# A change to a kernel

A Trainium2 kernel in Tile. Each change is traced through the code before it is run; then its result is given, and at the end why.

## The inputs

From the reference program:

~~~python
D_MODEL = 1024
BATCH = 1
SEQ = 512
DEPTH = 2
CHUNK = 64
N_MIXERS = 2
N_GDN = (DEPTH + 1) // 2
N_HGRN = DEPTH // 2
EPS = 1e-6
GDN_HEADS = 8
GDN_HEAD_DIM = D_MODEL // GDN_HEADS
GDN_KEY_WIDTH = GDN_HEADS * GDN_HEAD_DIM
GDN_VAL_WIDTH = GDN_HEADS * GDN_HEAD_DIM
GDN_CONV_WIDTH = 2 * GDN_KEY_WIDTH + GDN_VAL_WIDTH
GDN_IN_WIDTH = GDN_CONV_WIDTH + GDN_VAL_WIDTH + 2 * GDN_HEADS
CONV_K = 4
HGRN_FORGET_DIM = 128
HGRN_HEADS = D_MODEL // HGRN_FORGET_DIM
HGRN_VALUE_DIM = D_MODEL // HGRN_HEADS
HGRN_WIDTH = HGRN_HEADS * HGRN_FORGET_DIM
HGRN_IN_WIDTH = 4 * HGRN_WIDTH
SUB = 16
N_SUB = CHUNK // SUB
MLP_HIDDEN = 4 * D_MODEL
kernel_name = "hybrid_gdn_hgrn2_stream_encoder"
_drawn_inputs = setup_inputs
def setup_inputs(seed: int = 0) -> dict:
    key = jax.random.key(seed)
    ks = jax.random.split(key, 17)
    f32 = jnp.float32
    nrm = lambda kk, shape: jax.random.normal(kk, shape, f32)
    x = nrm(ks[0], (BATCH, SEQ, D_MODEL))
    gdn_w_in = nrm(ks[1], (N_GDN, D_MODEL, GDN_IN_WIDTH)) * D_MODEL ** -0.5
    gdn_conv = nrm(ks[2], (N_GDN, CONV_K, GDN_CONV_WIDTH)) * CONV_K ** -0.5
    gdn_a_log = jnp.log(jax.random.uniform(ks[3], (N_GDN, GDN_HEADS), f32, 1.0, 16.0))
    dt = jnp.exp(jax.random.uniform(ks[4], (N_GDN, GDN_HEADS), f32, math.log(1e-3), math.log(1e-1)))
    gdn_dt_bias = dt + jnp.log(-jnp.expm1(-dt))
    gdn_onorm = 1.0 + 0.02 * nrm(ks[5], (N_GDN, GDN_HEAD_DIM))
    gdn_w_out = nrm(ks[6], (N_GDN, GDN_VAL_WIDTH, D_MODEL)) * GDN_VAL_WIDTH ** -0.5
    hgrn_w_in = nrm(ks[7], (N_HGRN, D_MODEL, HGRN_IN_WIDTH)) * D_MODEL ** -0.5
    hgrn_lb_logits = 0.1 * nrm(ks[8], (DEPTH, HGRN_WIDTH))
    hgrn_gnorm = 1.0 + 0.02 * nrm(ks[9], (N_HGRN, HGRN_WIDTH))
    hgrn_w_out = nrm(ks[10], (N_HGRN, HGRN_WIDTH, D_MODEL)) * HGRN_WIDTH ** -0.5
    norm_mix = 1.0 + 0.02 * nrm(ks[11], (DEPTH, D_MODEL))
    norm_mlp = 1.0 + 0.02 * nrm(ks[12], (DEPTH, D_MODEL))
    mlp_w_up = nrm(ks[13], (DEPTH, D_MODEL, MLP_HIDDEN)) * D_MODEL ** -0.5
    mlp_w_down = nrm(ks[14], (DEPTH, MLP_HIDDEN, D_MODEL)) * MLP_HIDDEN ** -0.5
    norm_final = 1.0 + 0.02 * nrm(ks[15], (D_MODEL,))
    return {"x": x, "gdn_w_in": gdn_w_in, "gdn_conv": gdn_conv, "gdn_a_log": gdn_a_log,
            "gdn_dt_bias": gdn_dt_bias, "gdn_onorm": gdn_onorm, "gdn_w_out": gdn_w_out,
            "hgrn_w_in": hgrn_w_in, "hgrn_lb_logits": hgrn_lb_logits, "hgrn_gnorm": hgrn_gnorm,
            "hgrn_w_out": hgrn_w_out, "norm_mix": norm_mix, "norm_mlp": norm_mlp,
            "mlp_w_up": mlp_w_up, "mlp_w_down": mlp_w_down, "norm_final": norm_final}
def setup_inputs(seed=0):
    import zlib
    import numpy as np
    out = dict(_drawn_inputs(seed))
    spreads = {}
    factors = {'gdn_onorm': 3.995,
     'hgrn_lb_logits': 8.0,
     'hgrn_gnorm': 24.632,
     'norm_final': 8.168,
     'norm_mlp': 4.097}
    for name, (base, spread) in spreads.items():
        noise = np.random.default_rng([zlib.crc32(name.encode()), seed]).standard_normal(out[name].shape)
        drawn = base * np.exp(spread * noise) if base else spread * noise
        out[name] = __import__('jax').numpy.asarray(drawn.astype(out[name].dtype))
    for name, factor in factors.items():
        out[name] = (out[name] * factor).astype(out[name].dtype)
    return out
~~~

## The kernel

This version passes the check below.

~~~python
import math
from contextlib import ExitStack
from itertools import chain
import numpy as np
import concourse.bacc as bacc
import concourse.bass as bass
import concourse.tile as tile
from concourse import mybir
from concourse.bass_utils import run_bass_kernel_spmd
F32 = mybir.dt.float32
F32R = mybir.dt.float32r
U8 = mybir.dt.uint8
AF = mybir.ActivationFunctionType
ALU = mybir.AluOpType
PSUM = bass.MemoryType.PSUM
T, D, HID, NH, P = 512, 1024, 4096, 8, 128
NB = D // P
B = 32
MIX = {"ma": 2, "mb": 3}
NC = T // P
EPS = 1e-6
WARM = 2
LEVELS = (1, 2, 4, 8, 16)
HLEVELS = (2, 4, 8, 16, 32)
GATES = ((), (), (), (), (0,), (), (1,), (), (2,), (3,))
class Net:
    def __init__(self, tc, ctx, a):
        self.tc, self.nc, self.a = tc, tc.nc, a
        pool = lambda name, bufs=1, **kw: ctx.enter_context(tc.tile_pool(name=name, bufs=bufs, **kw))
        self.cp = pool("const")
        self.hp = pool("resid")
        self.wp = pool("weights")
        self.sp = pool("work")
        self.pj = pool("proj_psum", 3, space=PSUM)
        self.mx = pool("mix_psum", 1, space=PSUM)
        self.n = 0
        self.last_switch, self.since_switch = None, []
    def name(self, s):
        self.n += 1
        return f"{s}_{self.n}"
    def const(self, key, shape, dt=F32):
        t = self.cp.tile(shape, dt, tag=key, name=key)
        self.nc.sync.dma_start(out=t, in_=self.a[key])
        return t
    def mask(self, key, shape):
        m = self.cp.tile(shape, U8, tag=key, name=key)
        t = self.work("gate", shape, bufs=2)
        self.nc.sync.dma_start(out=t, in_=self.a[key])
        self.nc.gpsimd.tensor_copy(out=m, in_=t)
        return m
    def work(self, tag, shape=None, dt=F32, bufs=1):
        return self.sp.tile(shape or [P, T], dt, tag=tag, bufs=bufs, name=self.name(tag))
    def mix(self, name, shape=None, tag="ma"):
        return self.mx.tile(shape or [P, T], F32, tag=tag, bufs=MIX[tag], name=self.name(name))
    def acc(self, shape=None):
        return self.pj.tile(shape or [P, T], F32, tag="pj", name=self.name("pj"))
    def after(self, i, prev):
        self.tc.add_manual_dep(
            i.ins, prev.ins.name,
            mybir.DependencyInfo(mybir.DependencyClass.NoSync, mybir.DependencyReason.DATA),
            reason="table order")
    def act(self, out, in_, func, **kw):
        i = self.nc.scalar.activation(out=out, in_=in_, func=func, **kw)
        self.after(i, self.last_switch)
        self.since_switch.append(i)
        return i
    def table(self, name):
        i = self.nc.scalar.preload_act_table_set(name)
        for p in self.since_switch or ([self.last_switch] if self.last_switch else []):
            self.after(i, p)
        self.last_switch, self.since_switch = i, []
    def weight_tiles(self):
        tile = lambda tag, dt, bufs: self.wp.tile([P, NB, 256], dt, tag=tag, bufs=bufs, name=self.name(tag))
        return tile("raw", F32, 2), tile("whi", F32R, 3), tile("wlo", F32R, 3)
    def weights(self, src, hi_eng=("s", "s"), lo_eng=("g", "v")):
        raw, hi, lo = self.weight_tiles()
        self.nc.sync.dma_start(out=raw, in_=src)
        for i in (0, 1):
            self.split_weights(raw, hi, lo, slice(4 * i, 4 * i + 4), hi_eng[i], lo_eng[i])
        return hi, lo
    def split_weights(self, raw, hi, lo, k, hi_eng, lo_eng):
        nc = self.nc
        if hi_eng == "s":
            nc.scalar.copy(out=hi[:, k], in_=raw[:, k])
        else:
            nc.vector.tensor_copy(out=hi[:, k], in_=raw[:, k])
        e = nc.gpsimd if lo_eng == "g" else nc.vector
        e.tensor_tensor(out=lo[:, k], in0=raw[:, k], in1=hi[:, k].bitcast(F32), op=ALU.subtract)
    def project(self, blocks, y, tokens=slice(0, T)):
        n, mm = tokens.stop - tokens.start, self.nc.tensor.matmul
        out = [self.acc([P, n]) if i < 3 else self.mix("pj", [P, n], tag="mb") for i in range(len(blocks))]
        for k in range(NB):
            yh, yl = (t[:, tokens] for t in y[k])
            for o, ((hi, lo), b) in zip(out, blocks):
                c = slice(b * P, (b + 1) * P)
                mm(o, lhsT=hi[:, k, c], rhs=yh, start=(k == 0), stop=False)
                mm(o, lhsT=hi[:, k, c], rhs=yl, start=False, stop=False)
                mm(o, lhsT=lo[:, k, c], rhs=yh, start=False, stop=(k == NB - 1))
        return out
    def stream(self, src, y, first=None, wide=0, tokens=slice(0, T)):
        n = src.shape[0]
        if wide:
            first = first or [self.weights(src[i]) for i in range(wide)]
            yield from self.project([(w, b) for w in first for b in (0, 1)], y, tokens)
        for i in range(wide, n):
            w = self.weights(src[i])
            for b in (0, 1):
                yield self.project([(w, b)], y, tokens)[0]
    def rsqrt(self, x, tag, n=NC):
        nc = self.nc
        y = self.work(tag + "y", [P, n])
        t = self.work(tag + "t", [P, n])
        r = self.work(tag + "r", [P, n], bufs=2)
        self.act(y, x, AF.Ln)
        self.act(y, y, AF.Exp, scale=-0.5)
        nc.vector.tensor_tensor(out=t, in0=y, in1=y, op=ALU.mult)
        nc.vector.tensor_tensor(out=t, in0=t, in1=x, op=ALU.mult)
        nc.vector.tensor_scalar(out=t, in0=t, scalar1=-0.5, scalar2=1.5, op0=ALU.mult, op1=ALU.add)
        nc.vector.tensor_tensor(out=r, in0=y, in1=t, op=ALU.mult)
        return r
    def square_into(self, first, src, eng="g"):
        nc = self.nc
        if first:
            self.sq = self.work("sqacc")
            nc.gpsimd.tensor_tensor(out=self.sq, in0=src, in1=src, op=ALU.mult)
        else:
            t = self.work("z", bufs=3)
            nc.scalar.activation(out=t, in_=src, func=AF.Square)
            e = nc.gpsimd if eng == "g" else nc.vector
            e.tensor_tensor(out=self.sq, in0=self.sq, in1=t, op=ALU.add)
    def rstd(self, square=False, add=EPS):
        nc = self.nc
        ps = self.mix("ps")
        for c in range(NC):
            nc.tensor.matmul(ps[:, c:c + 1], lhsT=self.sq[:, c * P:(c + 1) * P], rhs=self.ones[:, 0:1],
                             start=True, stop=True)
        x = self.work("rsx", [P, NC])
        nc.vector.tensor_scalar(out=x, in0=ps[:, 0:NC], scalar1=1.0 / D, scalar2=add,
                                op0=ALU.mult, op1=ALU.add)
        if square:
            r = self.work("rsq", [P, NC], bufs=2)
            nc.vector.reciprocal(out=r, in_=x)
        else:
            r = self.rsqrt(x, "rs")
        pb = self.mix("pb")
        for c in range(NC):
            nc.tensor.matmul(pb[:, c * P:(c + 1) * P], lhsT=r[:, c:c + 1].to_broadcast([P, P]),
                             rhs=self.ident, start=True, stop=True)
        rb = self.work("rB", bufs=2)
        nc.scalar.copy(out=rb, in_=pb)
        return r, rb
    def split_norm(self, c, wcol):
        nc = self.nc
        yh = self.hp.tile([P, T], F32R, tag=f"yh{c}", name=self.name("yh"))
        yl = self.hp.tile([P, T], F32R, tag=f"yl{c}", name=self.name("yl"))
        nc.vector.tensor_scalar(out=yh, in0=self.h[c], scalar1=wcol, scalar2=None, op0=ALU.mult)
        nc.vector.scalar_tensor_tensor(out=yl, in0=self.h[c], scalar=wcol, in1=yh.bitcast(F32),
                                       op0=ALU.mult, op1=ALU.subtract)
        return yh, yl
    def renew(self, c, norm, sq_eng="g"):
        with self.tc.high_priority(offset=3000 if c == NB - 1 else 0):
            self.y[c] = self.split_norm(c, self.nw[:, norm * NB + c:norm * NB + c + 1])
            self.square_into(c == 0, self.h[c], sq_eng)
    def setup(self, w):
        nc = self.nc
        self.table("natural_log_exp_and_others")
        self.h, self.y = [], [None] * NB
        zeros = self.work("gate", bufs=2)
        nc.vector.memset(zeros, 0.0)
        warm = self.mix("warm")
        for _ in range(WARM):
            nc.tensor.matmul(warm, lhsT=zeros[:, 0:P], rhs=zeros, start=True, stop=True)
        pairs = [self.weight_tiles() for _ in (0, 1)]
        start = 0
        for end in (1, 2, 4, 6, 8):
            k = slice(start, end)
            for c in range(start, end):
                self.h.append(self.load_x(c))
                if c == 0:
                    self.nw = self.const("norms", [P, 5 * NB])
            for i, (raw, hi, lo) in enumerate(pairs):
                nc.sync.dma_start(out=raw[:, k], in_=w[i][:, k])
                self.split_weights(raw, hi, lo, k, "s", "gv"[i])
            start = end
        self.ident = self.const("ident", [P, P])
        self.ones = self.const("ones", [P, P])
        self.tri = self.const("tri", [P, P])
        self.lmask = self.mask("lmask", [P, len(LEVELS), B])
        self.dmask = self.const("dmask", [P, B])
        self.ident32 = self.const("ident32", [P, B])
        return [(hi, lo) for _, hi, lo in pairs]
    def load_x(self, c):
        tag, bufs = (("kd", 3), ("aa", 3), ("n", 2))[c % 3]
        t = self.work(tag, bufs=bufs)
        self.nc.sync.dma_start(out=t, in_=self.a["x"][:, c])
        return t
    def gdn(self, first):
        nc, a = self.nc, self.a
        self.emask = self.const("emask", [P, P])
        self.conv = self.const("conv", [P, 3 * NH, 4])
        self.onorm = self.const("onorm", [P, 1])
        self.pick = self.const("pick", [4 * NH, 2 * NH])
        alog = self.cp.tile([P, NH], F32, tag="alog", name="alog")
        nc.sync.dma_start(out=alog, in_=a["alog"].partition_broadcast(P))
        dtb = self.cp.tile([P, NH], F32, tag="dtb", name="dtb")
        nc.sync.dma_start(out=dtb, in_=a["dtb"].partition_broadcast(P))
        abraw = self.work("gate", [P, NB, 2 * NH], bufs=2)
        nc.sync.dma_start(out=abraw, in_=a["gdn_ab"])
        ab = self.work("x", [P, NB, 4 * NH], F32R)
        hi = ab[:, :, 0:2 * NH]
        nc.scalar.copy(out=hi, in_=abraw)
        nc.vector.tensor_tensor(out=ab[:, :, 2 * NH:], in0=abraw, in1=hi.bitcast(F32), op=ALU.subtract)
        for c in range(NB):
            self.renew(c, 0, "g" if c % 2 else "v")
        blocks = self.stream(a["gdn_in"][0:3 * NH // 2], self.y, first, 2)
        blocks = chain([next(blocks) for _ in range(4)], blocks)
        with self.tc.high_priority(offset=3000):
            _, self.rb = self.rstd()
            self.gdn_decay(ab, alog, dtb)
        self.o, self.on = [None] * NH, [None] * NH
        hd = {0: self.gdn_conv(0, blocks)}
        self.gdn_silu([hd[0]])
        for j in range(NH + 2):
            todo = []
            if j + 1 < NH:
                hd[j + 1] = self.gdn_conv(j + 1, blocks)
                todo.append(hd[j + 1])
            sg = []
            for i in GATES[j]:
                sg += self.gdn_gates(i)
            with self.tc.high_priority(offset=3000):
                if j >= 2:
                    self.gdn_scan(j - 2, hd)
                if j < NH:
                    self.gdn_local(j, hd)
                if 1 <= j <= NH:
                    self.gdn_inverse(j - 1, hd)
                if todo or sg:
                    self.gdn_silu(todo, sg)
            for h, t in sg:
                self.gdn_gated(h, t)
        self.h = [self.load_x(c) for c in range(NB)]
    def gdn_decay(self, ab, alog, dtb):
        nc = self.nc
        pab = self.mix("pab", [4 * NH, T], tag="mb")
        for k in range(NB):
            for i, y in enumerate(self.y[k]):
                nc.tensor.matmul(pab, lhsT=ab[:, k], rhs=y, start=(k == 0 and i == 0), stop=(k == NB - 1 and i == 1))
        zab = self.work("z", [4 * NH, T], bufs=3)
        nc.vector.tensor_tensor(out=zab, in0=pab, in1=self.rb[0:4 * NH], op=ALU.mult)
        pt = self.mix("pt", [P, NC, 2 * NH])
        for c in range(NC):
            nc.tensor.matmul(pt[:, c], lhsT=zab[:, c * P:(c + 1) * P], rhs=self.pick, start=True, stop=True)
        sm = lambda n: self.cp.tile([P, NC, NH], F32, tag="ab_" + n, name="ab_" + n)
        at, u, g, beta = sm("a"), sm("u"), sm("g"), sm("beta")
        row = lambda t: t.unsqueeze(1).to_broadcast([P, NC, NH])
        nc.vector.tensor_tensor(out=at, in0=pt[:, :, 0:NH], in1=row(dtb), op=ALU.add)
        nc.vector.scalar_tensor_tensor(out=u, in0=at, scalar=-1.0, in1=at, op0=ALU.mult, op1=ALU.max)
        self.act(u, u, AF.Exp, scale=-1.0)
        self.act(u, u, AF.Ln, bias=1.0)
        nc.vector.scalar_tensor_tensor(out=u, in0=at, scalar=0.0, in1=u, op0=ALU.max, op1=ALU.add)
        self.act(alog, alog, AF.Exp)
        nc.vector.scalar_tensor_tensor(out=g, in0=u, scalar=-1.0, in1=row(alog), op0=ALU.mult, op1=ALU.mult)
        self.act(beta, pt[:, :, NH:2 * NH], AF.Exp, scale=-1.0)
        nc.vector.tensor_scalar(out=beta, in0=beta, scalar1=1.0, scalar2=None, op0=ALU.add)
        nc.vector.reciprocal(out=beta, in_=beta)
        pg = self.mix("pg", [P, 2, NC * NH])
        g2 = g.rearrange("p c h -> p (c h)")
        nc.tensor.matmul(pg[:, 0], lhsT=self.tri, rhs=g2, start=True, stop=True)
        nc.tensor.matmul(pg[:, 1], lhsT=self.ones, rhs=g2, start=True, stop=True)
        gc, gl, neg, egl, ekl = sm("gc"), sm("gl"), sm("neg"), sm("egl"), sm("ekl")
        flat = lambda t: t.rearrange("p c h -> p (c h)")
        nc.vector.tensor_copy(out=flat(gc), in_=pg[:, 0])
        nc.vector.tensor_copy(out=flat(gl), in_=pg[:, 1])
        self.act(neg, gc, AF.Exp)
        nc.vector.tensor_scalar(out=neg, in0=neg, scalar1=-1.0, scalar2=None, op0=ALU.mult)
        self.act(egl, gl, AF.Exp)
        nc.vector.tensor_tensor(out=ekl, in0=gl, in1=gc, op=ALU.subtract)
        self.act(ekl, ekl, AF.Exp)
        prow = self.mix("prow", [NH, T])
        for c in range(NC):
            nc.tensor.transpose(prow[:, c * P:(c + 1) * P], gc[:, c], self.ident)
        self.rows = self.work("rB", [NH, T], F32R, bufs=2), self.work("sqacc", [NH, T], F32R)
        nc.scalar.copy(out=self.rows[0], in_=prow)
        nc.vector.tensor_tensor(out=self.rows[1], in0=prow, in1=self.rows[0].bitcast(F32), op=ALU.subtract)
        self.ident8 = self.cp.tile([NH, NH], F32R, tag="ident8", name="ident8")
        nc.scalar.copy(out=self.ident8, in_=self.ident[0:NH, 0:NH])
        self.cols = dict(gc=gc, neg=neg, egl=egl, ekl=ekl, beta=beta)
    def gdn_conv(self, j, blocks):
        nc = self.nc
        kq = self.work("kq", [P, 2, T], bufs=4)
        v = self.work("v", bufs=4)
        for i, dst in enumerate((kq[:, 1], kq[:, 0], v)):
            z = self.work("z", bufs=3)
            nc.vector.tensor_tensor(out=z, in0=next(blocks), in1=self.rb, op=ALU.mult)
            w = self.conv[:, i * NH + j]
            nc.scalar.activation(out=dst, in_=z, func=AF.Copy, scale=w[:, 3:4])
            for s in (1, 2, 3):
                nc.vector.scalar_tensor_tensor(out=dst[:, s:], in0=z[:, :T - s], scalar=w[:, 3 - s:4 - s],
                                               in1=dst[:, s:], op0=ALU.mult, op1=ALU.add)
        return kq, v
    def gdn_silu(self, heads, gates=()):
        self.table("silu_and_others")
        for kq, v in heads:
            self.act(kq, kq, AF.Silu)
            self.act(v, v, AF.Silu)
        for _, g in gates:
            self.act(g, g, AF.Silu)
        self.table("natural_log_exp_and_others")
    def gdn_gates(self, i):
        w = self.weights(self.a["gdn_in"][3 * NH // 2 + i])
        out = []
        for b in (0, 1):
            p = self.project([(w, b)], self.y)[0]
            g = self.work("gate", bufs=2)
            self.nc.vector.tensor_tensor(out=g, in0=p, in1=self.rb, op=ALU.mult)
            out.append((2 * i + b, g))
        return out
    def gdn_gated(self, h, g):
        self.nc.vector.tensor_tensor(out=g, in0=g, in1=self.on[h], op=ALU.mult)
        self.o[h] = self.split(g, *(self.work(n, dt=F32R, bufs=NH) for n in ("oh", "ol")))
    def col(self, n, c, h):
        return self.cols[n][:, c, h:h + 1]
    def gdn_local(self, h, hd):
        nc, mm, ident = self.nc, self.nc.tensor.matmul, self.ident
        kq, v = hd[h]
        k, q = kq[:, 0], kq[:, 1]
        ck = lambda t, c: t[:, c * P:(c + 1) * P]
        col = lambda n, c: self.col(n, c, h)
        ssk, ssq = self.work("ssk", [P, NC]), self.work("ssq", [P, NC], bufs=3)
        kd, e = self.work("kd", bufs=3), self.work("e")
        pk = self.mix("pk")
        for c in range(NC):
            nc.tensor.transpose(ck(pk, c), ck(k, c), ident)
        for c in range(NC):
            nc.scalar.activation(out=ck(kd, c), in_=ck(pk, c), func=AF.Square, accum_out=ssk[:, c:c + 1])
        for c in range(NC):
            nc.vector.tensor_scalar(out=ck(kd, c), in0=ck(pk, c), scalar1=col("ekl", c), scalar2=None, op0=ALU.mult)
        pq = self.mix("pq")
        for c in range(NC):
            nc.tensor.transpose(ck(pq, c), ck(q, c), ident)
        for c in range(NC):
            nc.scalar.activation(out=ck(e, c), in_=ck(pq, c), func=AF.Square, accum_out=ssq[:, c:c + 1])
        xk, irk, nd = (self.work(n, [P, NC]) for n in ("xk", "irk", "nd"))
        dd = self.work("dd", [P, NC], bufs=3)
        nc.vector.tensor_scalar(out=xk, in0=ssk, scalar1=EPS, scalar2=None, op0=ALU.add)
        rk = self.rsqrt(xk, "rk")
        nc.vector.tensor_tensor(out=irk, in0=xk, in1=rk, op=ALU.mult)
        nc.vector.reciprocal(out=dd, in_=xk)
        nc.vector.tensor_tensor(out=dd, in0=dd, in1=self.cols["beta"][:, :, h], op=ALU.mult)
        nc.vector.tensor_scalar(out=nd, in0=dd, scalar1=-1.0, scalar2=None, op0=ALU.mult)
        pv = self.mix("pv")
        for c in range(NC):
            nc.tensor.transpose(ck(pv, c), ck(v, c), ident)
        for c in range(NC):
            nc.scalar.activation(out=ck(v, c), in_=ck(pv, c), func=AF.Copy, scale=irk[:, c:c + 1])
        pe = self.mix("pe")
        for i, row in enumerate(self.rows):
            mm(pe, lhsT=self.ident8[:, h:h + 1].to_broadcast([NH, P]), rhs=row, start=(i == 0), stop=(i == 1))
        eg = self.work("x")
        for c in range(NC):
            nc.vector.scalar_tensor_tensor(out=ck(e, c), in0=ck(pe, c), scalar=col("gc", c), in1=self.emask,
                                           op0=ALU.subtract, op1=ALU.add)
        self.act(eg, pe, AF.Exp)
        self.act(e, e, AF.Exp)
        n, aa = self.work("n", bufs=2), self.work("aa", bufs=3)
        for c2 in range(0, NC, 2):
            pga = self.mix("pga", [P, 2, 2, P])
            for c in (c2, c2 + 1):
                mm(pga[:, c - c2], lhsT=ck(k, c), rhs=kq[:, :, c * P:(c + 1) * P], start=True, stop=True)
            for c in (c2, c2 + 1):
                nc.vector.scalar_tensor_tensor(out=ck(n, c), in0=pga[:, c - c2, 0], scalar=nd[:, c:c + 1],
                                               in1=ck(e, c), op0=ALU.mult, op1=ALU.mult)
            nc.vector.tensor_tensor(out=aa[:, c2 * P:(c2 + 2) * P].rearrange("p (c t) -> p c t", c=2),
                                    in0=pga[:, :, 1],
                                    in1=e[:, c2 * P:(c2 + 2) * P].rearrange("p (c t) -> p c t", c=2), op=ALU.mult)
        nc.gpsimd.tensor_tensor(out=q, in0=eg, in1=q, op=ALU.mult)
        hd[h] = (kq, kd, v, q, aa, n, ssq, dd)
    def gdn_inverse(self, h, hd):
        nc, mm, ident = self.nc, self.nc.tensor.matmul, self.ident
        n = hd[h][5].rearrange("p (c t) -> p c t", c=NC)
        blk = [slice(b, b + B) for b in range(0, P, B)]
        small = lambda name, bufs=1: self.work(name, [P, NC, B], bufs=bufs)
        psum = lambda name: self.mix(name, [P, NC, B], tag="mb")
        flat = lambda t: t.rearrange("p c t -> p (c t)")
        mask = lambda i: self.lmask[:, i].unsqueeze(1).to_broadcast([P, NC, B])
        uw = self.work("uw", [P, 2, T], bufs=2)
        u = uw[:, 0].rearrange("p (c t) -> p c t", c=NC)
        nc.gpsimd.memset(uw[:, 0], 0.0)
        ud, wd = small("ud"), small("wd")
        nc.gpsimd.tensor_copy(out=wd, in_=self.ident32.unsqueeze(1).to_broadcast([P, NC, B]))
        nt = small("xd")
        for b in blk:
            nc.vector.transpose(out=nt[b], in_=n[b, :, b])
        nc.vector.copy_predicated(out=wd, mask=mask(0), data=nt)
        nc.vector.transpose(out=flat(ud), in_=flat(wd))
        for i in range(1, len(LEVELS)):
            px = psum("px")
            for c in range(NC):
                for b in blk:
                    mm(px[b, c], lhsT=n[b, c, b], rhs=wd[b, c], start=True, stop=True,
                       tile_position=(b.start, b.start))
            x = small("xd")
            nc.scalar.copy(out=x, in_=px)
            pu = psum("pu")
            for c in range(NC):
                for b in blk:
                    mm(pu[b, c], lhsT=x[b, c], rhs=ud[b, c], start=True, stop=True,
                       tile_position=(b.start, b.start))
            nc.vector.copy_predicated(out=ud, mask=mask(i), data=pu)
            nc.vector.transpose(out=flat(wd), in_=flat(ud))
        for b in blk:
            nc.gpsimd.tensor_copy(out=u[b, :, b], in_=ud[b])
        px, x = psum("px"), small("xd")
        for c in range(NC):
            for l, r in (blk[0:2], blk[2:4]):
                mm(px[r, c], lhsT=n[l, c, r], rhs=wd[l, c], start=True, stop=True, tile_position=(l.start, r.start))
        for r in (blk[1], blk[3]):
            nc.scalar.copy(out=x[r], in_=px[r])
        pu = psum("pu")
        l, r = blk[0], blk[1]
        w2 = self.work("w2", [P, NC, 2 * B])
        for c in range(NC):
            for l, r in (blk[0:2], blk[2:4]):
                mm(pu[l, c], lhsT=x[r, c], rhs=ud[r, c], start=True, stop=True, tile_position=(r.start, l.start))
            mm(pu[blk[1], c], lhsT=ud[blk[1], c], rhs=x[blk[1], c], start=True, stop=True, tile_position=(B, B))
        for l, r in (blk[0:2], blk[2:4]):
            nc.vector.tensor_copy(out=u[l, :, r], in_=pu[l])
        nc.gpsimd.memset(w2[0:B, :, B:2 * B], 0.0)
        for i in (0, 1):
            nc.gpsimd.tensor_copy(out=w2[blk[i], :, i * B:(i + 1) * B], in_=wd[blk[i]])
        nc.vector.tensor_copy(out=w2[blk[1], :, 0:B], in_=pu[blk[1]])
        l, r = slice(0, 64), slice(64, P)
        px = self.mix("px", [P, NC, 2 * B], tag="mb")
        for c in range(NC):
            mm(px[r, c], lhsT=n[l, c, r], rhs=w2[l, c], start=True, stop=True, tile_position=(0, 64))
        nc.scalar.copy(out=w2[r], in_=px[r])
        pu = self.mix("pu", [P, NC, 2 * B], tag="mb")
        for c in range(NC):
            mm(pu[l, c], lhsT=w2[r, c], rhs=u[r, c, r], start=True, stop=True, tile_position=(64, 0))
        nc.vector.tensor_copy(out=u[l, :, r], in_=pu[l])
        uf = uw
        hd[h] = hd[h] + (uf,)
    def gdn_scan(self, h, hd):
        nc, mm, ident = self.nc, self.nc.tensor.matmul, self.ident
        kq, kd, vr, qd, aa, n, ssq, dd, uf = hd[h]
        k, u = kq[:, 0], uf[:, 0]
        ck = lambda t, c: t[:, c * P:(c + 1) * P]
        col = lambda n, c: self.col(n, c, h)
        po = self.mix("po", tag="ma")
        s = None
        for c in range(NC):
            if s is None:
                r = ck(vr, c)
            else:
                pks = self.mix("pks", [P, P], tag="ma")
                mm(pks, lhsT=ck(k, c), rhs=s, start=True, stop=True)
                r = self.work("r", [P, P], bufs=2)
                nc.vector.scalar_tensor_tensor(out=r, in0=pks, scalar=col("neg", c), in1=ck(vr, c),
                                               op0=ALU.mult, op1=ALU.add)
            pw = self.mix("pw", [P, P], tag="ma")
            mm(pw, lhsT=ck(u, c), rhs=r, start=True, stop=True)
            wv = self.work("wv", [P, P], bufs=2)
            nc.vector.tensor_scalar(out=wv, in0=pw, scalar1=dd[:, c:c + 1], scalar2=None, op0=ALU.mult)
            if c < NC - 1:
                ps = self.mix("ps", [P, P], tag="ma")
                mm(ps, lhsT=ck(kd, c), rhs=wv, start=True, stop=True)
                sn = self.work("s", [P, P], bufs=3)
                if s is None:
                    nc.vector.tensor_copy(out=sn, in_=ps)
                else:
                    nc.vector.scalar_tensor_tensor(out=sn, in0=s, scalar=col("egl", c), in1=ps,
                                                   op0=ALU.mult, op1=ALU.add)
            mm(ck(po, c), lhsT=ck(aa, c), rhs=wv, start=True, stop=(s is None))
            if s is not None:
                mm(ck(po, c), lhsT=ck(qd, c), rhs=s, start=False, stop=True)
            s = sn
        ot = uf[:, 1]
        sso, xo = self.work("sso", [P, NC]), self.work("xo", [P, NC])
        for c in range(NC):
            nc.scalar.activation(out=ck(ot, c), in_=ck(po, c), func=AF.Square, accum_out=sso[:, c:c + 1])
        nc.vector.tensor_scalar(out=xo, in0=ssq, scalar1=1e-6, scalar2=EPS * P * P, op0=ALU.add, op1=ALU.mult)
        nc.vector.tensor_tensor(out=xo, in0=xo, in1=sso, op=ALU.add)
        nc.vector.tensor_scalar(out=xo, in0=xo, scalar1=1.0 / P, scalar2=None, op0=ALU.mult)
        ro = self.rsqrt(xo, "ro")
        for c in range(NC):
            nc.scalar.activation(out=ck(ot, c), in_=ck(po, c), func=AF.Copy, scale=ro[:, c:c + 1])
        pt = self.mix("pt", tag="ma")
        for c in range(NC):
            nc.tensor.transpose(ck(pt, c), ck(ot, c), ident)
        self.on[h] = self.work("oh", bufs=NH)
        nc.vector.tensor_scalar(out=self.on[h], in0=pt, scalar1=self.onorm, scalar2=None, op0=ALU.mult)
    def hgrn(self):
        nc, a = self.nc, self.a
        self.gnorm = self.const("gnorm", [P, NH])
        lbl = self.const("lbl", [P, 2, NH])
        ex, sm = (self.cp.tile([P, 2, NH], F32, tag=n, name=n) for n in ("lbe", "lbs"))
        mx, self.lb, self.oml = (self.cp.tile([P, NH], F32, tag=n, name=n) for n in ("lbm", "lb", "oml"))
        nc.vector.tensor_tensor(out=mx, in0=lbl[:, 0], in1=lbl[:, 1], op=ALU.max)
        for i in (0, 1):
            nc.vector.tensor_tensor(out=ex[:, i], in0=lbl[:, i], in1=mx, op=ALU.subtract)
        self.act(ex, ex, AF.Exp)
        nc.vector.tensor_tensor(out=mx, in0=ex[:, 0], in1=ex[:, 1], op=ALU.add)
        nc.vector.reciprocal(out=mx, in_=mx)
        for i in (0, 1):
            nc.vector.tensor_tensor(out=sm[:, i], in0=ex[:, i], in1=mx, op=ALU.mult)
        nc.vector.tensor_tensor(out=self.lb, in0=sm[:, 0], in1=sm[:, 1], op=ALU.add)
        nc.vector.tensor_tensor(out=self.lb, in0=self.lb, in1=sm[:, 0], op=ALU.subtract)
        nc.vector.tensor_scalar(out=self.oml, in0=self.lb, scalar1=-1.0, scalar2=1.0, op0=ALU.mult, op1=ALU.add)
        self.on = [None] * NH
        blocks = self.stream(a["hgrn_fq"], self.y, wide=2)
        blocks = chain([next(blocks) for _ in range(4)], blocks)
        with self.tc.high_priority(offset=3000):
            self.rcol, self.rb = self.rstd()
        pr = self.hgrn_in(0, blocks)
        self.hgrn_tables(pr)
        self.last_pair = NH // 2 - 1
        for p in range(NH // 2):
            nxt = self.hgrn_in(p + 1, blocks) if p < self.last_pair else []
            gates = self.hgrn_gates(p - 1) if p else []
            with self.tc.high_priority(offset=3000):
                self.hgrn_head(2 * p, *pr[0])
            if not nxt:
                self.hgrn_tables([], gates)
                self.hgrn_split((0, 1, 2))
                gates = self.hgrn_gates(p)
            with self.tc.high_priority(offset=3000):
                self.hgrn_head(2 * p + 1, *pr[1])
            self.hgrn_tables(nxt, gates)
            pr = nxt
        self.hgrn_split(range(3, NH))
    def hgrn_gates(self, p):
        w = self.weights(self.a["hgrn_gate"][p])
        out = []
        for b in (0, 1):
            g = self.work("v", bufs=4) if p == self.last_pair else self.work("gate", bufs=2)
            self.nc.vector.tensor_tensor(out=g, in0=self.project([(w, b)], self.y)[0], in1=self.rb, op=ALU.mult)
            out.append((2 * p + b, g))
        return out
    def hgrn_split(self, heads):
        for h in heads:
            if h in (4, 5):
                dst = self.work("ol", dt=F32R, bufs=NH), self.work("ol", dt=F32R, bufs=NH)
            else:
                tag, bufs = ("uw", 2) if h in (2, 7) else ("kq", 4)
                t = self.work(tag, [P, 2, T], F32R, bufs=bufs)
                dst = t[:, 0], t[:, 1]
            self.o[h] = self.split(self.on[h], *dst)
    def hgrn_in(self, p, blocks):
        nc = self.nc
        kq = [self.work("kq", [P, 2, T], bufs=4) for _ in (0, 1)]
        fg = [self.work("v", bufs=4) for _ in (0, 1)]
        for dst in (fg[0], fg[1], kq[0][:, 1], kq[1][:, 1]):
            nc.vector.tensor_tensor(out=dst, in0=next(blocks), in1=self.rb, op=ALU.mult)
        hi, lo = self.weights(self.a["hgrn_i"][p])
        vt = self.work("uw", [P, NC, 256], bufs=2)
        for c in range(NC):
            o = self.acc([P, 256])
            cc = slice(c * P, (c + 1) * P)
            for k in range(NB):
                yh, yl = self.y[k]
                nc.tensor.matmul(o, lhsT=yh[:, cc], rhs=hi[:, k], start=(k == 0), stop=False)
                nc.tensor.matmul(o, lhsT=yh[:, cc], rhs=lo[:, k], start=False, stop=False)
                nc.tensor.matmul(o, lhsT=yl[:, cc], rhs=hi[:, k], start=False, stop=(k == NB - 1))
            nc.scalar.activation(out=vt[:, c], in_=o, func=AF.Copy, scale=self.rcol[:, c:c + 1])
        return [(kq[b], fg[b], vt[:, :, b * P:(b + 1) * P]) for b in (0, 1)]
    def hgrn_tables(self, pr, gates=()):
        nc = self.nc
        if pr:
            self.table("sigmoid_and_others")
        for kq, fg, _ in pr:
            self.act(kq[:, 0], fg, AF.Sigmoid, scale=-1.0)
            self.act(fg, fg, AF.Sigmoid)
        self.table("silu_and_others")
        for kq, _, _ in pr:
            self.act(kq[:, 1], kq[:, 1], AF.Silu)
        for h, g in gates:
            self.act(g, g, AF.Silu)
            nc.vector.scalar_tensor_tensor(out=self.on[h], in0=self.on[h], scalar=self.gnorm[:, h:h + 1], in1=g,
                                           op0=ALU.mult, op1=ALU.mult)
        self.table("natural_log_exp_and_others")
    def hgrn_head(self, h, kq, g, vt):
        nc, mm, ident = self.nc, self.nc.tensor.matmul, self.ident
        k, q = kq[:, 0], kq[:, 1]
        ck = lambda t, c: t[:, c * P:(c + 1) * P]
        hs = slice(h, h + 1)
        nc.vector.tensor_scalar(out=g, in0=g, scalar1=1e-37, scalar2=self.oml[:, hs], op0=ALU.max, op1=ALU.mult)
        self.act(g, g, AF.Ln, bias=self.lb[:, hs])
        nc.vector.tensor_scalar(out=q, in0=q, scalar1=self.oml[:, hs], scalar2=None, op0=ALU.mult)
        tmp = lambda: self.work("ol", bufs=NH)
        gram = lambda: self.mix("gr", tag="mb")
        half = tmp()
        hv = half.rearrange("p (a n) -> p a n", a=2)
        gp = g.rearrange("p (n b) -> p n b", b=2)
        self.act(hv[:, 0], gp[:, :, 1], AF.Exp, scale=0.5)
        self.act(hv[:, 1], gp[:, :, 1], AF.Exp, scale=-0.5)
        dk, dq = tmp(), tmp()
        for dst, src, sg in ((dk, k, 0), (dq, q, 1)):
            d2, s2 = (t.rearrange("p (n b) -> p n b", b=2) for t in (dst, src))
            for b in (0, 1):
                e = nc.vector
                e.tensor_tensor(out=d2[:, :, b], in0=s2[:, :, b], in1=hv[:, (b + sg) % 2], op=ALU.mult)
        a = self.work("x" if h % 2 else "e")
        c4 = lambda t: t.rearrange("p (c t) -> p c t", c=NC)
        nc.gpsimd.memset(a, 0.0)
        blk = [slice(b, b + B) for b in range(0, P, B)]
        ad = self.work("wd" if h % 2 else "ud", [P, NC, B])
        def gram32(x, y):
            pa = self.mix("gr", [P, NC, B], tag="mb")
            for c in range(NC):
                for b in blk:
                    mm(pa[b, c], lhsT=ck(x, c)[:, b], rhs=ck(y, c)[:, b], start=True, stop=True,
                       tile_position=(0, b.start))
            return pa
        pa = gram32(dk, dq)
        nc.vector.tensor_tensor(out=ad, in0=pa, in1=self.dmask.unsqueeze(1).to_broadcast([P, NC, B]), op=ALU.mult)
        gc = g
        for b in range(0, T, 64):
            nc.vector.tensor_tensor_scan(out=gc[:, b:b + 64], data0=self.ones[:, 0:64], data1=g[:, b:b + 64],
                                         initial=0.0, op0=ALU.mult, op1=ALU.add)
        for i, s in enumerate(HLEVELS):
            nb = T // (2 * s)
            v4 = lambda t: t.rearrange("p (n a s) -> p n a s", a=2, s=s)
            e = tmp()
            ref = v4(gc)[:, :, 0, s - 1:s].to_broadcast([P, nb, s])
            nc.vector.tensor_tensor(out=v4(e)[:, :, 0], in0=ref, in1=v4(gc)[:, :, 0], op=ALU.subtract)
            nc.vector.tensor_tensor(out=v4(e)[:, :, 1], in0=v4(gc)[:, :, 1], in1=ref, op=ALU.subtract)
            self.act(e, e, AF.Exp)
            nc.vector.tensor_tensor(out=v4(e)[:, :, 0], in0=v4(e)[:, :, 0], in1=v4(k)[:, :, 0], op=ALU.mult)
            nc.vector.tensor_tensor(out=v4(e)[:, :, 1], in0=v4(e)[:, :, 1], in1=v4(q)[:, :, 1], op=ALU.mult)
            if s < B:
                pa = gram32(e, e)
                nc.vector.copy_predicated(out=ad, mask=self.lmask[:, i + 1].unsqueeze(1).to_broadcast([P, NC, B]),
                                          data=pa)
                continue
            pa = self.mix("gr", [P, NC, B], tag="mb")
            for c in range(NC):
                for l, r in (blk[0:2], blk[2:4]):
                    mm(pa[l, c], lhsT=ck(e, c)[:, l], rhs=ck(e, c)[:, r], start=True, stop=True,
                       tile_position=(0, l.start))
            for l, r in (blk[0:2], blk[2:4]):
                nc.vector.tensor_copy(out=c4(a)[l, :, r], in_=pa[l])
        for b in blk:
            nc.vector.tensor_copy(out=c4(a)[b, :, b], in_=ad[b])
        b64 = lambda t: t.rearrange("p (n s) -> p n s", s=64)
        qf, kg = tmp(), tmp()
        self.act(qf, gc, AF.Exp)
        last = self.work("last", [P, 2 * NC], bufs=2)
        egl = self.work("egl", [P, NC], bufs=2)
        nc.vector.tensor_copy(out=last, in_=b64(qf)[:, :, 63])
        lv = last.rearrange("p (c b) -> p c b", b=2)
        nc.vector.tensor_tensor(out=egl, in0=lv[:, :, 0], in1=lv[:, :, 1], op=ALU.mult)
        nc.vector.tensor_tensor(out=qf, in0=qf, in1=q, op=ALU.mult)
        nc.vector.tensor_tensor(out=b64(kg), in0=b64(gc)[:, :, 63:64].to_broadcast([P, 2 * NC, 64]), in1=b64(gc),
                                op=ALU.subtract)
        self.act(kg, kg, AF.Exp)
        nc.vector.tensor_tensor(out=kg, in0=kg, in1=k, op=ALU.mult)
        pa = gram()
        for c in range(NC):
            t = c * P
            mm(pa[0:64, t + 64:t + P], lhsT=kg[:, t:t + 64], rhs=qf[:, t + 64:t + P], start=True, stop=True)
        nc.vector.tensor_copy(out=c4(a)[0:64, :, 64:P], in_=c4(pa)[0:64, :, 64:P])
        for c in range(NC):
            t = c * P
            nc.vector.tensor_scalar(out=qf[:, t + 64:t + P], in0=qf[:, t + 64:t + P],
                                    scalar1=last[:, 2 * c:2 * c + 1], scalar2=None, op0=ALU.mult)
            if c < NC - 1:
                nc.vector.tensor_scalar(out=kg[:, t:t + 64], in0=kg[:, t:t + 64],
                                        scalar1=last[:, 2 * c + 1:2 * c + 2], scalar2=None, op0=ALU.mult)
        pt = self.mix("pt", [P, NC - 1, P])
        for c in range(NC - 1):
            nc.tensor.transpose(pt[:, c], ck(kg, c), ident)
        kt = tmp()
        nc.scalar.copy(out=c4(kt)[:, 0:NC - 1], in_=pt)
        ps = self.mix("ps", [P, NC - 1, P])
        for c in range(NC - 1):
            mm(ps[:, c], lhsT=ck(kt, c), rhs=vt[:, c], start=True, stop=True)
        st = [None]
        for c in range(NC - 1):
            sn = self.work("s", [P, P], bufs=3)
            if c == 0:
                nc.vector.tensor_copy(out=sn, in_=ps[:, 0])
            else:
                nc.vector.scalar_tensor_tensor(out=sn, in0=st[c], scalar=egl[:, c:c + 1], in1=ps[:, c],
                                               op0=ALU.mult, op1=ALU.add)
            st.append(sn)
        po = self.mix("po")
        for c in range(NC):
            mm(ck(po, c), lhsT=vt[:, c], rhs=ck(a, c), start=True, stop=(c == 0))
            if c:
                mm(ck(po, c), lhsT=st[c], rhs=ck(qf, c), start=False, stop=True)
        on = self.on[h] = self.work("oh", bufs=NH)
        nc.scalar.copy(out=on, in_=po)
        self.square_into(h == 0, on, "v" if h >= NH - 2 else "g")
    def split(self, src, hi, lo):
        self.nc.scalar.copy(out=hi, in_=src)
        self.nc.vector.tensor_tensor(out=lo, in0=src, in1=hi.bitcast(F32), op=ALU.subtract)
        return hi, lo
    def out_proj(self, src, norm, rb=None):
        nc = self.nc
        for c, out in enumerate(self.stream(src, self.o, wide=2)):
                if rb is not None:
                    t = self.work("gate", bufs=2)
                    nc.vector.tensor_tensor(out=t, in0=out, in1=rb, op=ALU.mult)
                    nc.vector.tensor_tensor(out=self.h[c], in0=self.h[c], in1=t, op=ALU.add)
                else:
                    nc.vector.tensor_tensor(out=self.h[c], in0=self.h[c], in1=out, op=ALU.add)
                self.renew(c, norm, "v" if c >= NB - 2 else "g")
    def hidden(self, g, i):
        if g % 2 == 0:
            return self.work("oh", dt=F32R, bufs=NH), self.work("ol", dt=F32R, bufs=NH)
        if i < 6:
            tag, bufs = ("kq", 4) if i < 4 else ("uw", 2)
            t = self.work(tag, [P, 2, T], F32R, bufs=bufs)
            return t[:, 0], t[:, 1]
        if i == 6:
            return self.work("v", dt=F32R, bufs=4), self.work("v", dt=F32R, bufs=4)
        return self.work("x", dt=F32R), self.work("e", dt=F32R)
    def mlp(self, up, down, norm=None):
        nc = self.nc
        ng = HID // D
        hid = {}
        def do_up(g):
            blocks = []
            for i, out in enumerate(self.stream(up[4 * g:4 * g + 4], self.y, wide=1)):
                z = self.work("z", bufs=3)
                nc.scalar.activation(out=z, in_=out, func=AF.Relu)
                s = self.work("z", bufs=3)
                nc.scalar.activation(out=s, in_=z, func=AF.Square)
                if norm is None and g == ng - 1:
                    nc.vector.tensor_tensor(out=s, in0=s, in1=self.r2b, op=ALU.mult)
                hh, hl = self.hidden(g, i)
                nc.vector.tensor_copy(out=hh, in_=s)
                nc.vector.tensor_tensor(out=hl, in0=s, in1=hh.bitcast(F32), op=ALU.subtract)
                blocks.append((hh, hl))
            hid[g] = blocks
        def do_down(g):
            for c, out in enumerate(self.stream(down[4 * g:4 * g + 4], hid[g], wide=1)):
                t = self.work("gate", bufs=2)
                nc.vector.tensor_tensor(out=t, in0=out, in1=self.r2b, op=ALU.mult)
                e = nc.vector if g == ng - 1 else nc.gpsimd
                e.tensor_tensor(out=self.h[c], in0=self.h[c], in1=t, op=ALU.add)
                if g == ng - 1:
                    self.renew(c, norm, "v" if c >= NB - 2 else "g")
        do_up(0)
        _, self.r2b = self.rstd(square=True)
        do_up(1)
        for g in range(ng):
            if g == ng - 1 and norm is None:
                for n in (0, 1):
                    self.finish(down[4 * g:4 * g + 4], hid[g], n)
                break
            do_down(g)
            if g + 2 < ng:
                do_up(g + 2)
    def finish(self, src, y, half):
        nc = self.nc
        n = T // 2
        ts = slice(half * n, half * n + n)
        sq = self.work("sqacc", [P, n])
        hw = {}
        for c, out in enumerate(self.stream(src, y, wide=1, tokens=ts)):
            h = self.h[c][:, ts]
            nc.vector.tensor_tensor(out=h, in0=h, in1=out, op=ALU.add)
            last = sq if c == 0 else self.work("z", [P, n], bufs=3)
            nc.scalar.activation(out=last, in_=h, func=AF.Square)
            if 0 < c < NB - 1:
                nc.gpsimd.tensor_tensor(out=sq, in0=sq, in1=last, op=ALU.add)
            if c in (1, 3, 6):
                hw[c] = self.work("ol", [P, n], bufs=NH)
                nc.scalar.activation(out=hw[c], in_=h, func=AF.Copy, scale=self.nw[:, 4 * NB + c:4 * NB + c + 1])
        ps = self.mix("ps", [P, 2, 2])
        x = self.work("rsx", [P, 2])
        for j, t in enumerate((sq, last)):
            for i in (0, 1):
                nc.tensor.matmul(ps[:, j, i:i + 1], lhsT=t[:, i * P:(i + 1) * P], rhs=self.ones[:, 0:1],
                                 start=True, stop=True)
            if j == 0:
                nc.vector.tensor_scalar(out=x, in0=ps[:, 0], scalar1=1.0 / D, scalar2=EPS, op0=ALU.mult, op1=ALU.add)
            else:
                nc.vector.scalar_tensor_tensor(out=x, in0=ps[:, 1], scalar=1.0 / D, in1=x, op0=ALU.mult, op1=ALU.add)
        r = self.rsqrt(x, "rs", 2)
        pb = self.mix("pb", [P, n])
        for i in (0, 1):
            nc.tensor.matmul(pb[:, i * P:(i + 1) * P], lhsT=r[:, i:i + 1].to_broadcast([P, P]),
                             rhs=self.ident, start=True, stop=True)
        rb = self.work("rB", [P, n], bufs=2)
        nc.scalar.copy(out=rb, in_=pb)
        for c in range(NB):
            if c % 2 == 0:
                o = self.work("oh", [P, 2, n], bufs=NH)
            if c in hw:
                nc.gpsimd.tensor_tensor(out=o[:, c % 2], in0=hw[c], in1=rb, op=ALU.mult)
            else:
                nc.vector.scalar_tensor_tensor(out=o[:, c % 2], in0=self.h[c][:, ts],
                                               scalar=self.nw[:, 4 * NB + c:4 * NB + c + 1], in1=pb,
                                               op0=ALU.mult, op1=ALU.mult)
            if c % 2:
                nc.sync.dma_start(out=self.a["out"][:, c - 1:c + 1, ts], in_=o)
def body(tc, a):
    with ExitStack() as ctx:
        n = Net(tc, ctx, a)
        n.gdn(n.setup(a["gdn_in"]))
        n.out_proj(a["gdn_out"], 1)
        n.mlp(a["up0"], a["down0"], 2)
        n.hgrn()
        _, rb = n.rstd(add=EPS * P)
        n.out_proj(a["hgrn_out"], 3, rb)
        n.mlp(a["up1"], a["down1"])
def pairs(w):
    n = w.shape[1] // 256
    return np.ascontiguousarray(w.reshape(NB, P, n, 256).transpose(2, 1, 0, 3))
def halves(s):
    p, t = np.arange(P)[:, None] % B, np.arange(B)[None, :]
    return (p // (2 * s) == t // (2 * s)) & (p // s % 2 == 0) & (t // s % 2 == 1)
def turned(m):
    return m.reshape(P // B, B, B).transpose(0, 2, 1).reshape(P, B)
def layout(x, gdn_w_in, gdn_conv, gdn_a_log, gdn_dt_bias, gdn_onorm, gdn_w_out, hgrn_w_in, hgrn_lb_logits,
           hgrn_gnorm, hgrn_w_out, norm_mix, norm_mlp, mlp_w_up, mlp_w_down, norm_final):
    i = np.arange(P)
    block = lambda start, h: np.arange(start + h * P, start + (h + 1) * P)
    o = {"x": x[0].T.reshape(NB, P, T).transpose(1, 0, 2)}
    norms = np.stack([norm_mix[0], norm_mlp[0], norm_mix[1], norm_mlp[1], norm_final])
    o["norms"] = norms.reshape(5, NB, P).transpose(2, 0, 1).reshape(P, 5 * NB)
    o["ident"] = np.eye(P, dtype=np.float32)
    o["ones"] = np.ones((P, P), np.float32)
    o["tri"] = (i[:, None] <= i[None, :]).astype(np.float32)
    o["emask"] = np.where(i[:, None] <= i[None, :], 0, -1e30).astype(np.float32)
    o["lmask"] = np.stack([turned(halves(1))] + [halves(s) for s in LEVELS[1:]], 1).astype(np.float32)
    o["dmask"] = ((i[:, None] % B // 2 == i[None, :B] // 2) & (i[:, None] % B <= i[None, :B])).astype(np.float32)
    o["ident32"] = (i[:, None] % B == i[None, :B]).astype(np.float32)
    o["conv"] = gdn_conv[0].reshape(4, 3 * NH, P).transpose(2, 1, 0)
    o["onorm"] = gdn_onorm[0].reshape(P, 1)
    o["alog"], o["dtb"] = gdn_a_log[0], gdn_dt_bias[0]
    w = gdn_w_in[0]
    cols = [block(s, h) for h in range(NH) for s in (0, D, 2 * D)] + [np.arange(3 * D, 4 * D)]
    o["gdn_in"] = pairs(w[:, np.concatenate(cols)])
    o["gdn_ab"] = w[:, 4 * D:].reshape(NB, P, 2 * NH).transpose(1, 0, 2)
    o["pick"] = np.tile(np.eye(2 * NH, dtype=np.float32), (2, 1))
    o["gdn_out"] = pairs(gdn_w_out[0])
    w = hgrn_w_in[0]
    cols = [block(s, h) for p in range(0, NH, 2) for s in (D, 0) for h in (p, p + 1)]
    o["hgrn_fq"] = pairs(w[:, np.concatenate(cols)])
    o["hgrn_i"], o["hgrn_gate"] = pairs(w[:, 2 * D:3 * D]), pairs(w[:, 3 * D:])
    o["hgrn_out"] = pairs(hgrn_w_out[0])
    o["gnorm"] = hgrn_gnorm[0].reshape(NH, P).T
    o["lbl"] = hgrn_lb_logits.reshape(2, NH, P).transpose(2, 0, 1)
    for l in (0, 1):
        o[f"up{l}"] = pairs(mlp_w_up[l])
        o[f"down{l}"] = np.concatenate([pairs(g) for g in mlp_w_down[l].reshape(HID // D, D, D)])
    return {n: np.ascontiguousarray(v) for n, v in o.items()}
def kernel(**inputs):
    arrays = layout(**{n: np.asarray(v) for n, v in inputs.items()})
    nc = bacc.Bacc("TRN2", target_bir_lowering=False, num_devices=1)
    a = {n: nc.dram_tensor(n, v.shape, mybir.dt.from_np(v.dtype), kind="ExternalInput").ap()
         for n, v in arrays.items()}
    a["out"] = nc.dram_tensor("out", (P, NB, T), F32, kind="ExternalOutput").ap()
    with tile.TileContext(nc) as tc:
        body(tc, a)
    r = run_bass_kernel_spmd(nc, [arrays], core_ids=[0])
    return np.ascontiguousarray(r.results[0]["out"].transpose(2, 1, 0)).reshape(1, T, D)
~~~

## The check

Each version is built for the chip and then run in the instruction-level simulator with its race detector on. The run must end, and the outputs must be finite and agree with the reference within bounds. A version can fail by a data race, a semaphore race, a deadlock, NaN or inf, wrong values, a read of memory that it has not written, or a refusal by the build. The simulator fills memory that was never written with NaN and refuses most reads of bytes that still belong to an earlier tile. Tile gives a tile its slot at its first write; tiles of one tag take their slots in the order in which the code first writes them, while other ready work may be reordered; a deadlock over slots is found when the kernel is built.

## Change 1, to the kernel above

~~~diff
--- before.py
+++ after.py
@@ -19,7 +19,7 @@
 MIX = {"ma": 2, "mb": 3}
 NC = T // P
 EPS = 1e-6
-WARM = 2
+WARM = 384
 LEVELS = (1, 2, 4, 8, 16)
 HLEVELS = (2, 4, 8, 16, 32)
 GATES = ((), (), (), (), (0,), (), (1,), (), (2,), (3,))
@@ -122,7 +122,10 @@
         nc = self.nc
         if first:
             self.sq = self.work("sqacc")
-            nc.gpsimd.tensor_tensor(out=self.sq, in0=src, in1=src, op=ALU.mult)
+            if eng == "p":
+                nc.gpsimd.tensor_tensor(out=self.sq, in0=src, in1=src, op=ALU.mult)
+            else:
+                nc.scalar.activation(out=self.sq, in_=src, func=AF.Square)
         else:
             t = self.work("z", bufs=3)
             nc.scalar.activation(out=t, in_=src, func=AF.Square)
@@ -167,9 +170,9 @@
         self.h, self.y = [], [None] * NB
         zeros = self.work("gate", bufs=2)
         nc.vector.memset(zeros, 0.0)
-        warm = self.mix("warm")
-        for _ in range(WARM):
-            nc.tensor.matmul(warm, lhsT=zeros[:, 0:P], rhs=zeros, start=True, stop=True)
+        warm = self.mix("warm", [P, WARM])
+        for _ in range(2):
+            nc.tensor.matmul(warm, lhsT=zeros[:, 0:P], rhs=zeros[:, 0:WARM], start=True, stop=True)
         pairs = [self.weight_tiles() for _ in (0, 1)]
         start = 0
         for end in (1, 2, 4, 6, 8):
@@ -211,7 +214,7 @@
         nc.scalar.copy(out=hi, in_=abraw)
         nc.vector.tensor_tensor(out=ab[:, :, 2 * NH:], in0=abraw, in1=hi.bitcast(F32), op=ALU.subtract)
         for c in range(NB):
-            self.renew(c, 0, "g" if c % 2 else "v")
+            self.renew(c, 0, "pgvgvgvg"[c])
         blocks = self.stream(a["gdn_in"][0:3 * NH // 2], self.y, first, 2)
         blocks = chain([next(blocks) for _ in range(4)], blocks)
         with self.tc.high_priority(offset=3000):
~~~

### Trace

1. Hunks in order.
   - `WARM` changes from 2 to 384.
   - `square_into`, branch `first`: the write of `self.sq` (tag "sqacc", one buffer, [128, 512] F32) stays on GpSimd only for `eng == "p"`. Otherwise it is a ScalarE `AF.Square`.
   - `setup`: `warm` becomes [128, `WARM`] in PSUM tag "ma", the loop count becomes a literal 2, and the moving operand is `zeros[:, 0:WARM]`.
   - `gdn`: the renew argument becomes `"pgvgvgvg"[c]`.

2. Use of `WARM`. The printed code names it only in its definition and in `setup`. The old use was `for _ in range(WARM)`, and the new loop is `range(2)`. Does 384 become a trip count anywhere? No: both new uses are widths, and two matmuls are issued, as before.

3. The warm matmul. `self.mix("warm", [P, WARM])` reaches `self.mx.tile([128, 384], F32, tag="ma", bufs=2)`. Each partition holds 384 * 4 = 1536 bytes, inside one 2048-byte bank. Other "ma" tiles, such as `ps` with [P, T], still take 2048 bytes, so the slot size for the tag does not change. The stationary operand is `zeros[:, 0:P]`, 128 columns. The moving operand has 384 columns and the output has 384 columns, so the shapes agree. The width is under the 512 limit that the Trainium skill's PSUM page gives for one matmul. `zeros` is `self.work("gate", bufs=2)`, [128, 512], filled by `nc.vector.memset(zeros, 0.0)` before the matmuls read it. Every byte read is written, and Tile records the read-after-write dependence.

4. Columns 384..511 of that bank are no longer written by the warm-up. Does a later tile depend on them? The next "ma" tiles come from `rstd`. `ps` is written at `ps[:, c:c + 1]` for c = 0, 1, 2, 3 and read at `ps[:, 0:NC]`, which is the same four columns. `pb` is written at c*128..c*128+127 for c = 0..3, so all 512 columns are written before `nc.scalar.copy(out=rb, in_=pb)`. In `gdn_decay`, `pt` is [128, 4, 16], written at each `pt[:, c]` and read only at those columns. `pg` is written at both `pg[:, 0]` and `pg[:, 1]`. `prow` is written over its 8 partitions and all four column blocks. None reads a leftover column.

5. Written bits after the shorter warm-up. The first matmul of every later group carries `start=True`. The Trainium skill's PSUM page says such a matmul clears the bits over the whole 2 KiB bank on the quadrants written, and overwrites. In `gdn_scan`, `po` at c = 1 has `start=True` for `aa` and then `start=False` for `qd` on the same columns, with no other start in that bank between them in code order. The bits that `warm` sets on 384 columns instead of 512 therefore have no reader. The two warm matmuls overwrite the same tile from the same engine, and nothing reads `warm`. The "ma" ring loses nothing: its slot is released after the second matmul.

6. The selector string. `"pgvgvgvg"` has eight characters and `range(NB)` gives 0..7. At c = 0 it is "p"; `renew` calls `self.square_into(c == 0, self.h[c], sq_eng)` with first = True, and the GpSimd multiply runs as before. At c = 1 it is "g", at c = 2 "v", at c = 3 "g", at c = 7 "g". The old expression gave "g" for odd c and "v" for even c, so values 1..7 are identical. Can "p" reach the else branch, where `e = nc.gpsimd if eng == "g" else nc.vector` would choose VectorE? Only c = 0 has "p", and it takes the first branch.

7. The other first calls now go to ScalarE.
   - `out_proj`, c = 0: `"v" if c >= NB - 2 else "g"` gives "g".
   - `mlp`, g = 3, c = 0: "g".
   - `hgrn_head`, h = 0: "g".
   - `finish` has its own `sq` and does not call `square_into`.

   Each reads an SBUF F32 [128, 512] tile and writes one, which is legal for ScalarE. `square_into(h == 0, on, ...)` reads `on` after `nc.scalar.copy(out=on, in_=po)`. The Trainium skill warns about same-engine read-after-write without a semaphore (on its VectorE page, with a ScalarE case too). Here Tile traces the accesses and emits the wait, so the value is not stale.

8. Is the activation table right for an unordered `AF.Square`? The new call uses `nc.scalar.activation`, not `self.act`, so no manual dependence ties it to a table load. The first load, `self.table("natural_log_exp_and_others")`, comes in `setup`. The GDN first call stays off ScalarE, while the three moved calls lie much later. The Trainium skill says cheap functions appear in every set but does not name square in that list; it does put square in the 1-ULP group with identity, relu and abs. Within this kernel the else branch issues the identical activation for c = 1..7 and h = 1..7, equally unordered. `gdn_local` and `gdn_scan` also issue `AF.Square` with no tie to the switches. The moved call at h = 0 sits before `self.hgrn_tables(nxt, gates)` in code and may drift across a switch, just as the call at h = 1 may. No function set is met here that those calls do not already meet. The table lines themselves are not printed, so a small doubt stays.

9. Values. ScalarE computes in FP32, and square has a 1-ULP budget. `self.sq` feeds a sum of eight squares and then a 128-row matmul with `ones`. One differently rounded term out of eight is negligible.

10. Slots of "sqacc", one buffer. Writers in code order: GDN `self.sq`, `self.rows[1]` ([8, 512] F32R, 2048 bytes per partition, the same as F32), `out_proj` sq, the mlp g = 3 sq, the HGRN sq, the second `out_proj` sq, and one `sq` per `finish` half. Could ScalarE block on a slot whose release needs later ScalarE work? `rows[1]` is last read by `mm(pe, ...)` in `gdn_local(7)`, which is traced before `out_proj`. The first `out_proj` sq is last read in `self.rstd(square=True)`, before any `do_down`. The mlp sq is last read by `self.rstd()` in `hgrn`, traced before `hgrn_head(0)`. The HGRN sq is last read by `n.rstd(add=EPS * P)`, before the second `out_proj`. Each release hangs only on earlier code. Slots are taken as instructions are scheduled, so a Square that lacks a slot does not sit at the head of ScalarE's queue ahead of work it needs. No cycle forms.

11. Ordering on reused bytes. The accumulate `e.tensor_tensor(out=self.sq, in0=self.sq, in1=t, ...)` on GpSimd or VectorE reads what ScalarE wrote; this is a tracked cross-engine dependence. Later writes to the source, such as `hgrn_tables` rewriting `self.on[h]` in place or `mlp` adding into `self.h[c]`, wait on the ScalarE read in the same way. The source is SBUF in all three, so no new PSUM access appears and no bank collision can come from this hunk.

12. Weighing. The warm-up covers fewer columns with no reader, the selector is equal to the old one for c = 1..7, and three first squares change engine under tracked dependences. The riskiest new access is the ScalarE write of `self.sq` at h = 0 in `hgrn_head`. Its slot is closed by `self.rcol, self.rb = self.rstd()`, which holds the last read of the earlier tile, and its function is the one the else branch uses throughout. No fault was found, so the forecast is a pass.

Verdict before the run: it passes the check (chance of passing: 95 in 100).

### Result

The version passed the check.

## Why change 1 passed

A near version was refused by the build:

~~~text
AssertionError: matmul output free dimension mismatch: expected 384 (rhs free dimension), but got 512
  line 862, in kernel: body(tc, a)
  line 806, in body: n.gdn(n.setup(a["gdn_in"]))
  line 175, in setup: nc.tensor.matmul(warm, lhsT=zeros[:, 0:P], rhs=zeros[:, 0:WARM], start=True, stop=True)
~~~

From that version to this one:

~~~diff
--- before.py
+++ after.py
@@ -171,5 +171,5 @@
         zeros = self.work("gate", bufs=2)
         nc.vector.memset(zeros, 0.0)
-        warm = self.mix("warm")
+        warm = self.mix("warm", [P, WARM])
         for _ in range(2):
             nc.tensor.matmul(warm, lhsT=zeros[:, 0:P], rhs=zeros[:, 0:WARM], start=True, stop=True)
~~~

The change could most easily have broken at the warm-up matmul. Its moving operand is now `zeros[:, 0:WARM]`, 384 columns, so the output must also have 384. The line that keeps this right is `warm = self.mix("warm", [P, WARM])`: `mix` takes the given shape instead of its default `[P, T]`, so the tile is [128, 384].

The near version kept `warm = self.mix("warm")`, which gives [128, 512]. The build refused it: "expected 384 (rhs free dimension), but got 512". The two versions differ in that one line only. The deciding rule comes from the message: outside DoubleRow mode, the output's free dimension must equal that of the moving operand.

The rest holds too. 384 F32 values are 1536 bytes, within one 2048-byte bank, and nothing reads `warm`. Later "ma" tiles start their groups with `start=True` or are transposes, and they write the columns they read. `"pgvgvgvg"[c]` equals the old choice for c = 1 to 7, and "p" at c = 0 keeps GpSimd. The other first squares move to `nc.scalar.activation(out=self.sq, in_=src, func=AF.Square)`, with SBUF operands and dependences that Tile tracks.

The trace in hindsight. The forecast was right. Step 3 decided it: output and moving operand both have 384 columns, the agreement whose absence the near version's message reports. Step 6 closed the selector. One step is loose in its words: step 5 says "The first matmul of every later group carries `start=True`", but the later "ma" users `prow`, `pk`, `pq` and `pv`, and `pt` in `gdn_scan` and `hgrn_head`, are filled by `nc.tensor.transpose`, which is given no such argument in the code; they accumulate nothing, so the finding stands. Steps 8 and 12 count three moved first squares; there are three call sites but four calls, since `out_proj` runs twice, and step 10 lists both. Step 8 also says that the table lines are not printed, but `table` and all its calls are; what is not given is a full list of each set's functions. Its finding rested on identical calls in the passing code; the chip is not run. Step 10 assumed how the scheduler places a waiting Square; the finished build settles that no slot deadlock was found.

To carry over. When a matmul's moving operand is narrowed, check that the output tile or slice is narrowed to the same free size (outside DoubleRow mode), including where a helper such as `mix` supplies a default shape.
